# A change to a kernel

A Trainium2 kernel in Tile for eight cores. Each change is traced through the code before it is run; then its result is given, and at the end why.

## The inputs

From the reference program:

~~~python
D_MODEL = 1024
BATCH = 1
SEQ = 512
DEPTH = 2
D_MIX = D_MODEL
CA = D_MIX // 2
A_GROUPS = 8
CONV_WIDTH = 31
CB = D_MIX // 2
GB = 4
DB = CB // GB
CHUNK = 128
N_HEADS = 16
HEAD_DIM = D_MIX // N_HEADS
Q_BLOCK = 128
D_FF = 2816
N_EVEN = (DEPTH + 1) // 2
N_ODD = DEPTH // 2
EPS = 1e-6
kernel_name = "hybrid_conv_gmlp_stickbreaking_macaron"
_drawn_inputs = setup_float32
def setup_float32(seed: int = 0) -> dict:
    key = jax.random.key(0)
    ks = iter(jax.random.split(key, 32))
    f32 = jnp.float32
    def nrm(shape, fan_in):
        return jax.random.normal(next(ks), shape, f32) * (fan_in ** -0.5)
    def gain(shape):
        return 1.0 + 0.02 * jax.random.normal(next(ks), shape, f32)
    def bias(shape, s=0.02):
        return s * jax.random.normal(next(ks), shape, f32)
    return {
        "x": jax.random.normal(next(ks), (BATCH, SEQ, D_MODEL), f32),
        "g_ffn1": gain((DEPTH, D_MODEL)),
        "w_ffn1_gate": nrm((DEPTH, D_MODEL, D_FF), D_MODEL),
        "w_ffn1_up": nrm((DEPTH, D_MODEL, D_FF), D_MODEL),
        "w_ffn1_down": nrm((DEPTH, D_FF, D_MODEL), D_FF),
        "g_mix": gain((DEPTH, D_MODEL)),
        "w_in_ab": nrm((N_EVEN, D_MODEL, 2 * CA + 2 * CB), D_MODEL),
        "conv_w": nrm((N_EVEN, CONV_WIDTH, CA), CONV_WIDTH),
        "conv_b": bias((N_EVEN, CA)),
        "ln_a_g": gain((N_EVEN, CA)),
        "ln_a_b": bias((N_EVEN, CA)),
        "ln_v_g": gain((N_EVEN, GB, DB)),
        "ln_v_b": bias((N_EVEN, GB, DB)),
        "sp_w": nrm((N_EVEN, GB, CHUNK, CHUNK), CHUNK),
        "sp_b": 1.0 + bias((N_EVEN, GB, CHUNK), 0.1),
        "w_out_ab": nrm((N_EVEN, CA + CB, D_MODEL), CA + CB),
        "w_qkv": nrm((N_ODD, D_MODEL, 3 * D_MIX), D_MODEL),
        "w_o": nrm((N_ODD, D_MIX, D_MODEL), D_MIX),
        "g_ffn2": gain((DEPTH, D_MODEL)),
        "w_ffn2_gate": nrm((DEPTH, D_MODEL, D_FF), D_MODEL),
        "w_ffn2_up": nrm((DEPTH, D_MODEL, D_FF), D_MODEL),
        "w_ffn2_down": nrm((DEPTH, D_FF, D_MODEL), D_FF),
        "g_final": gain((D_MODEL,)),
    }
def setup_float32(seed=0):
    import zlib
    import numpy as np
    out = dict(_drawn_inputs(seed))
    spreads = {}
    factors = {'g_ffn1': 4.817,
     'g_mix': 2.753,
     'conv_b': 3.974,
     'ln_a_g': 7.214,
     'ln_a_b': 7.502,
     'ln_v_g': 7.275,
     'ln_v_b': 7.749,
     'g_ffn2': 6.987,
     'g_final': 2.824}
    for name, (base, spread) in spreads.items():
        noise = np.random.default_rng([zlib.crc32(name.encode()), seed]).standard_normal(out[name].shape)
        drawn = base * np.exp(spread * noise) if base else spread * noise
        out[name] = __import__('jax').numpy.asarray(drawn.astype(out[name].dtype))
    for name, factor in factors.items():
        out[name] = (out[name] * factor).astype(out[name].dtype)
    return out
def setup_inputs():
    return {k: jnp.asarray(v).astype(jnp.bfloat16) for k, v in setup_float32(0).items()}
~~~

## The kernel

This version passes the check below.

~~~python
from concourse import mybir
import concourse.bass as bass
from concourse.masks import make_identity
G = [list(range(8))]
BF = mybir.dt.bfloat16
F32 = mybir.dt.float32
ACT = mybir.ActivationFunctionType
ALU = mybir.AluOpType
AX = mybir.AxisListType
EPS = 1e-6
ALL8 = ("core_a", "core_b", "hbm")
def input_shard_spec():
    spec = {}
    for n in ("ffn1", "ffn2"):
        spec[f"w_{n}_gate"] = (None, None, ALL8)
        spec[f"w_{n}_up"] = (None, None, ALL8)
        spec[f"w_{n}_down"] = (None, ALL8, None)
    spec["conv_w"] = (None, None, ALL8)
    spec["conv_b"] = (None, ALL8)
    spec["ln_a_g"] = (None, ALL8)
    spec["ln_a_b"] = (None, ALL8)
    spec["ln_v_g"] = (None, ("core_a", "core_b"), "hbm")
    spec["ln_v_b"] = (None, ("core_a", "core_b"), "hbm")
    spec["sp_w"] = (None, ("core_a", "core_b"), None, None)
    spec["sp_b"] = (None, ("core_a", "core_b"), None)
    spec["w_o"] = (None, ALL8, None)
    return spec
def kernel(tc, ins, outs):
    nc = tc.nc
    out = outs[0]
    from contextlib import ExitStack
    ctx = ExitStack()
    with ctx:
        const = ctx.enter_context(tc.sbuf_pool(name="const", bufs=1))
        wp = ctx.enter_context(tc.sbuf_pool(name="wp", bufs=1))
        hp = ctx.enter_context(tc.sbuf_pool(name="hp", bufs=2))
        work = ctx.enter_context(tc.sbuf_pool(name="work", bufs=2))
        psm = ctx.enter_context(tc.psum_pool(name="psm", bufs=6))
        pst = ctx.enter_context(tc.psum_pool(name="pst", bufs=2))
        pid = nc.sync.partition_id()
        E_ = mybir.EngineType
        ctx.enter_context(tc.manual_schedule(engines={E_.PE, E_.Activation, E_.DVE, E_.Pool, E_.SP}))
        W = {}
        flat = {}
        queue = []
        def later(o, i):
            queue.append((o, i))
        def ffn_weights(n, l):
            t = wp.tile([128, 8704], BF, name=f"w_{n}_{l}")
            flat[n, l] = t
            g = t[:, 0:2816].rearrange("p (k f) -> p k f", k=8)
            u = t[:, 2816:5632].rearrange("p (k f) -> p k f", k=8)
            d = t[:, 5632:8704].rearrange("p (k f) -> p k f", k=3)
            W[n, l] = (g, u, d)
            gs = ins[f"w_{n}_gate"][l].rearrange("(k p) f -> p k f", p=128)
            us = ins[f"w_{n}_up"][l].rearrange("(k p) f -> p k f", p=128)
            ds_ = ins[f"w_{n}_down"][l]
            for q in range(2):
                later(g[:, 4 * q:4 * q + 4], gs[:, 4 * q:4 * q + 4])
                later(u[:, 4 * q:4 * q + 4], us[:, 4 * q:4 * q + 4])
            for q in range(3):
                w = min(128, 352 - 128 * q)
                later(d[0:w, q], ds_[128 * q:128 * q + w])
        def issue(n=1, after=None):
            for _ in range(min(n, len(queue))):
                o, i = queue.pop(0)
                dma = nc.sync.dma_start(out=o, in_=i)
                if after is not None:
                    tc.add_manual_dep(dma.ins, after.ins.name, mybir.DependencyInfo(mybir.DependencyClass.Sync, mybir.DependencyReason.DATA), reason="pace loads")
        warm = const.tile([128, 1], F32, name="warm")
        nc.vector.memset(warm[:], 0.0)
        nc.scalar.activation(warm[:], warm[:], ACT.Silu)
        vrowa = const.tile([16, 128], BF, name="vrowa")
        nc.scalar.dma_start(out=vrowa[:], in_=ins["g_ffn1"][:, :].rearrange("l (k p) -> (l k) p", p=128))
        xt = [const.tile([128, 1024], BF, name=f"xt{i}") for i in range(4)]
        def load_x(i):
            nc.sync.dma_start(out=xt[i][:], in_=ins["x"][0, i * 128:(i + 1) * 128, :])
        load_x(0)
        load_x(1)
        ffn_weights("ffn1", 0)
        issue(4)
        load_x(2)
        load_x(3)
        issue(3)
        xrow = const.tile([64, 1024], BF, name="xrow")
        for c in range(2):
            nc.sync.dma_start(out=xrow[32 * c:32 * c + 32], in_=ins["x"][0, bass.ds(pid * 32 + 256 * c, 32), :])
        vrow = const.tile([64, 128], BF, name="vrow")
        nc.vector.memset(vrow[:], 0.0)
        cbrow = const.tile([1, 64], BF, name="cbrow")
        spw = const.tile([128, 128], BF, name="spw")
        spb = const.tile([1, 128], BF, name="spb")
        lvg = const.tile([128, 64], BF, name="lvg")
        lvb = const.tile([128, 64], BF, name="lvb")
        def small_loads():
            nc.gpsimd.dma_start(out=vrow[0:16], in_=ins["g_mix"][:, :].rearrange("l (k p) -> (l k) p", p=128))
            nc.gpsimd.dma_start(out=vrow[16:32], in_=ins["g_ffn2"][:, :].rearrange("l (k p) -> (l k) p", p=128))
            nc.gpsimd.dma_start(out=vrow[32:40], in_=ins["g_final"][:].rearrange("(k p) -> k p", p=128))
            nc.gpsimd.dma_start(out=vrow[41:42, 0:64], in_=ins["ln_a_g"][:, :])
            nc.gpsimd.dma_start(out=vrow[42:43, 0:64], in_=ins["ln_a_b"][:, :])
            nc.gpsimd.dma_start(out=vrow[48:63, :], in_=ins["conv_w"][0, 0:30, :].rearrange("(k j) c -> k (j c)", j=2))
            nc.gpsimd.dma_start(out=vrow[63:64, 0:64], in_=ins["conv_w"][0, 30:31, :])
            nc.gpsimd.dma_start(out=cbrow[:], in_=ins["conv_b"][:, :])
            nc.gpsimd.dma_start(out=spw[:], in_=ins["sp_w"][0, 0])
            nc.gpsimd.dma_start(out=spb[:], in_=ins["sp_b"][0])
            nc.gpsimd.dma_start(out=lvg[:], in_=ins["ln_v_g"][0].to_broadcast([128, 64]))
            nc.gpsimd.dma_start(out=lvb[:], in_=ins["ln_v_b"][0].to_broadcast([128, 64]))
        win = wp.tile([128, 8, 320], BF, name="win")
        wi = ins["w_in_ab"][0].rearrange("(k p) f -> p k f", p=128)
        sib = nc.s_assert_within(pid + 1 - (pid % 2) * 2, 0, 7)
        for j, off in enumerate((pid * 64, pid * 64 + 512, pid * 64 + 1024, pid * 64 + 1536, sib * 64 + 1536)):
            later(win[:, :, 64 * j:64 * j + 64], wi[:, :, bass.ds(off, 64)])
        wout = wp.tile([128, 1024], BF, name="wout")
        for j in range(2):
            later(wout[64 * j:64 * j + 64], ins["w_out_ab"][0, bass.ds(pid * 64 + 512 * j, 64), :])
        ffn_weights("ffn2", 0)
        ffn_weights("ffn1", 1)
        wqkv = wp.tile([128, 8, 384], BF, name="wqkv")
        wq = ins["w_qkv"][0].rearrange("(k p) f -> p k f", p=128)
        for j in range(3):
            for q in range(2):
                later(wqkv[:, 4 * q:4 * q + 4, 128 * j:128 * j + 128], wq[:, 4 * q:4 * q + 4, bass.ds(pid * 128 + 1024 * j, 128)])
        wo = wp.tile([128, 1024], BF, name="wo")
        later(wo[:], ins["w_o"][0])
        ffn_weights("ffn2", 1)
        ones = const.tile([128, 128], BF, name="ones")
        nc.vector.memset(ones[:], 1.0)
        ident = const.tile([128, 128], BF, name="ident")
        make_identity(nc, ident[:])
        mhalf = const.tile([128, 2], F32, name="mhalf")
        nc.vector.memset(mhalf[:], -0.5)
        onesd = const.tile([128, 128], BF, name="onesd")
        nc.vector.memset(onesd[:], 1.0 / 1024.0)
        nones = const.tile([128, 128], BF, name="nones")
        nc.vector.memset(nones[:], -1.0)
        negm = const.tile([128, 128], BF, name="negm")
        nc.vector.memset(negm[:], 0.0)
        ntri = const.tile([128, 128], BF, name="ntri")
        identf = const.tile([32, 32], F32, name="identf")
        nc.vector.tensor_copy(out=identf[:], in_=ident[0:32, 0:32])
        apad = const.tile([128, 544], BF, name="apad")
        wps_ = psm.tile([128, 128], F32, name="mm", tag="mm")
        for i in range(22):
            nc.tensor.matmul(wps_[:], ones[:], ones[:], start=True, stop=True)
        veca = const.tile([128, 16], F32, name="veca")
        vps = pst.tile([128, 16], BF, name="st", tag="st")
        nc.tensor.transpose(vps[:], vrowa[:], ident[0:16, 0:16])
        nc.vector.tensor_copy(out=veca[:], in_=vps[:])
        for i in range(12):
            nc.tensor.matmul(wps_[:], ones[:], ones[:], start=True, stop=True)
        vec = const.tile([128, 64], F32, name="vec")
        gcol = {("ffn1", 0): veca[:, 0:8], ("ffn1", 1): veca[:, 8:16], ("mix", 0): vec[:, 0:8], ("mix", 1): vec[:, 8:16],
                ("ffn2", 0): vec[:, 16:24], ("ffn2", 1): vec[:, 24:32], "final": vec[:, 32:40]}
        lag, lab = vec[0:64, 41:42], vec[0:64, 42:43]
        dconv = const.tile([128, 16, 64], BF, name="dconv")
        wsT = const.tile([128, 128], BF, name="wsT")
        hT = [None, None]
        def first_norm(c):
            h = [hp.tile([128, 8, 4, 32], BF, name=f"h{c}{q}", tag=f"h{c}{q}") for q in range(2)]
            hT[c] = (h, None)
            dgs = []
            for j in range(2):
                x = xt[2 * c + j]
                rs = work.tile([128, 1], F32, name="rs0")
                if c == 0:
                    sq = work.tile([128, 1024], BF, name="sqx", bufs=1)
                    ss = work.tile([128, 1], F32, name="ss0")
                    nc.scalar.activation(sq[:], x[:], ACT.Square, accum_out=ss[:])
                    nc.vector.tensor_scalar(out=rs[:], in0=ss[:], scalar1=1.0 / 1024.0, scalar2=EPS, op0=ALU.mult, op1=ALU.add)
                else:
                    bst = work.tile([128, 2, 6], F32, name="bst0")
                    for i in range(2):
                        nc.vector.bn_stats(out=bst[:, i, :], in_=x[:, 512 * i:512 * i + 512])
                    mv = work.tile([128, 2], F32, name="bmv0")
                    nc.vector.bn_aggr(out=mv[:], in_=bst[:])
                    m2 = work.tile([128, 1], F32, name="m20")
                    nc.vector.scalar_tensor_tensor(out=m2[:], in0=mv[:, 0:1], scalar=mv[:, 0:1], in1=mv[:, 1:2], op0=ALU.mult, op1=ALU.add)
                    nc.vector.tensor_scalar_add(out=rs[:], in0=m2[:], scalar1=EPS)
                nc.gpsimd.tensor_tensor(out=rs[:], in0=rs[:], in1=mhalf[:, 0:1], op=ALU.pow)
                dgs.append(rs)
            yield
            g = gcol["ffn1", 0]
            for j in range(2):
                x = xt[2 * c + j]
                dg = work.tile([128, 128], BF, name="dg")
                nc.vector.tensor_scalar_mul(out=dg[:], in0=ident[:], scalar1=dgs[j][:])
                for q in range(2):
                    tp = psm.tile([128, 4, 128], F32, name="mm", tag="mm")
                    for k in range(4):
                        kk = 4 * q + k
                        nc.tensor.matmul(tp[:, k, :], x[:, kk * 128:(kk + 1) * 128], dg[:], start=(k == 0), stop=(k == 3), skip_group_check=True)
                    if q == 0:
                        nc.vector.tensor_tensor(out=h[q][:, 4 * j:4 * j + 4], in0=tp[:].rearrange("p k (r t) -> p r k t", t=32),
                                                in1=g[:, 0:4].unsqueeze(1).unsqueeze(3).to_broadcast([128, 4, 4, 32]), op=ALU.mult)
                    else:
                        for k in range(4):
                            nc.scalar.activation(h[q][:, 4 * j:4 * j + 4, k, :], tp[:, k, :].rearrange("p (r t) -> p r t", t=32), ACT.Copy, scale=g[:, 4 + k:5 + k])
                if j == 0:
                    yield
            yield
        xo = [const.tile([128, 8, 32], F32, name=f"xo{c}") for c in range(2)]
        def own_x():
            xps = psm.tile([128, 8, 64], BF, name="mm", tag="mm")
            for k in range(8):
                nc.tensor.transpose(xps[:, k, :], xrow[:, k * 128:(k + 1) * 128], ident[0:64, 0:64])
            for c in range(2):
                nc.vector.tensor_copy(out=xo[c][:], in_=xps[:, :, 32 * c:32 * c + 32])
        def more_constants():
            nc.gpsimd.memset(apad[:], 0.0)
            vps = pst.tile([128, 64], BF, name="st", tag="st")
            nc.tensor.transpose(vps[:], vrow[:], ident[0:64, 0:64])
            nc.vector.tensor_copy(out=vec[:], in_=vps[:])
            id2 = const.tile([128, 64], F32, name="id2")
            nc.vector.tensor_add(out=id2[:], in0=ident[:, 0:64], in1=ident[:, 64:128])
            nc.vector.tensor_scalar_mul(out=id2[:], in0=id2[:], scalar1=0.5)
            nc.gpsimd.tensor_tensor(out=dconv[:], in0=id2[:].unsqueeze(1).to_broadcast([128, 16, 64]),
                                    in1=vec[:, 48:64].unsqueeze(2).to_broadcast([128, 16, 64]), op=ALU.mult)
            wps = pst.tile([128, 128], BF, name="st", tag="st")
            nc.tensor.transpose(wps[:], spw[:], ident[:])
            nc.vector.tensor_copy(out=wsT[:], in_=wps[:])
            nc.gpsimd.affine_select(out=wsT[:], in_=wsT[:], compare_op=ALU.is_ge, fill=0.0, base=0,
                                    pattern=[[1, 128]], channel_multiplier=-1)
            nc.gpsimd.affine_select(out=ntri[:], in_=nones[:], compare_op=ALU.is_ge, fill=0.0, base=0,
                                    pattern=[[-1, 128]], channel_multiplier=1)
            nc.gpsimd.affine_select(out=negm[:], in_=negm[:], compare_op=ALU.is_gt, fill=-30000.0, base=0,
                                    pattern=[[1, 128]], channel_multiplier=-1)
        ownr = [None, None]
        def preload(func):
            nc.scalar.activation(warm[:], warm[:], func)
        def rhs_of(h, k):
            return h[k // 4][:, :, k % 4, :]
        def norm_steps(c, stage_recv, scale, gkey, own_r, on_pe, busy_act):
            x = xo[c]
            g = gcol[gkey]
            final = gkey == "final"
            sqs = []
            state = {}
            gather = ExitStack()
            def open_gather(outs, stream):
                state["cc"] = gather.enter_context(tc.collective(replica_groups=G, shared_outs=outs, sems=len(outs), stream=stream))
            def send(i, dst, src, every):
                cc = state["cc"]
                inc = cc.remote_dma_broadcast_einops(dst, src, remote_sem=cc.sems[i], repeat="R P F -> S P R F")
                cc.wait_inc(cc.sems[i], inc, acquire=[every])
            if final:
                xgs = []
            else:
                h = [hp.tile([128, 8, 4, 32], BF, name=f"h{c}{q}", tag=f"h{c}{q}") for q in range(2)]
                r = hp.tile([128, 8, 32], F32, name=f"r{c}", tag=f"r{c}")
            def piece(q):
                if q == 0 and not final:
                    open_gather([h[0][:], h[1][:], r[:]], f"ag{c}")
                xq = x[:, 4 * q:4 * q + 4, :]
                if on_pe:
                    ps = psm.tile([128, 128], F32, name="mm", tag="mm")
                    for R in range(8):
                        nc.tensor.matmul(ps[:], ident[:], stage_recv[q][:, R, :], start=(R == 0), stop=(R == 7))
                    red = ps[:].rearrange("p (m t) -> p m t", t=32)
                else:
                    rt = work.tile([128, 4, 32], F32, name=f"red{c}")
                    nc.vector.tensor_reduce(out=rt[:].rearrange("p m t -> p (m t)"), in_=stage_recv[q][:].rearrange("p r f -> p f r"), axis=AX.X, op=ALU.add)
                    red = rt[:]
                if own_r is None:
                    nc.vector.scalar_tensor_tensor(out=xq, in0=red, scalar=scale, in1=xq, op0=ALU.mult, op1=ALU.add)
                else:
                    rr = work.tile([128, 4, 32], F32, name=f"rr{c}")
                    nc.vector.scalar_tensor_tensor(out=rr[:], in0=red, scalar=scale, in1=own_r.unsqueeze(1).to_broadcast([128, 4, 32]), op0=ALU.mult, op1=ALU.mult)
                    nc.vector.tensor_tensor(out=xq, in0=rr[:], in1=xq, op=ALU.add)
                xg = work.tile([128, 4, 32], BF, name=f"xg{c}")
                nc.vector.tensor_tensor(out=xg[:], in0=xq, in1=g[:, 4 * q:4 * q + 4].unsqueeze(2).to_broadcast([128, 4, 32]), op=ALU.mult)
                sq = work.tile([128, 4, 32], BF, name=f"sq{c}")
                if on_pe and not final:
                    nc.vector.tensor_tensor(out=sq[:], in0=xq, in1=xq, op=ALU.mult)
                else:
                    nc.scalar.activation(sq[:], xq, ACT.Square)
                sqs.append(sq)
                if final:
                    xgs.append(xg)
                    return
                send(q, h[q][:].rearrange("p r m t -> p r (m t)"), xg[:].rearrange("p m t -> p (m t)"), h[q][:])
            def stats():
                sps = pst.tile([32, 1], F32, name="st", tag="st")
                for k in range(8):
                    nc.tensor.matmul(sps[:], sqs[k // 4][:, k % 4, :], onesd[:, 0:1], start=(k == 0), stop=(k == 7))
                ms = work.tile([32, 1], F32, name=f"ms{c}")
                nc.vector.tensor_scalar_add(out=ms[:], in0=sps[:], scalar1=EPS)
                nc.gpsimd.tensor_tensor(out=ms[:], in0=ms[:], in1=mhalf[0:32, 0:1], op=ALU.pow)
                state["ms"] = ms
                if final:
                    for q in range(2):
                        rows = psm.tile([32, 512], BF, name="mm", tag="mm")
                        for k in range(4):
                            nc.tensor.transpose(rows[:, k * 128:(k + 1) * 128], xgs[q][:, k, :], ident[:])
                        state[q] = rows
            def gather_rms():
                rps = pst.tile([128, 32], F32, name="st", tag="st")
                nc.tensor.matmul(rps[:], state["ms"][:].to_broadcast([32, 128]), identf[:], start=True, stop=True)
                rs = hp.tile([128, 32], F32, name=f"rsend{c}", tag=f"rsend{c}")
                if busy_act:
                    nc.vector.tensor_copy(out=rs[:], in_=rps[:])
                else:
                    nc.scalar.copy(out=rs[:], in_=rps[:])
                send(2, r[:], rs[:], r[:])
                gather.close()
                hT[c] = (h, r[:].rearrange("p r t -> p (r t)"))
                ownr[c] = rs[:]
            def gather_rows():
                every = flat[("ffn1", "ffn2")[c], 0][0:32, 0:8192].rearrange("p (q r f) -> p q r f", q=2, r=8)
                open_gather([every[:, 0], every[:, 1]], f"fin{c}")
                for q in range(2):
                    y = work.tile([32, 512], BF, name=f"y{q}")
                    if q == 0 and c == 1:
                        nc.scalar.activation(y[:], state[q][:], ACT.Copy, scale=state["ms"][:])
                    else:
                        nc.vector.tensor_scalar_mul(out=y[:], in0=state[q][:], scalar1=state["ms"][:])
                    send(q, every[:, q], y[:], every[:, q])
                gather.close()
                for q in range(2):
                    nc.sync.dma_start(out=out[0, 256 * c:256 * c + 256, 512 * q:512 * q + 512].rearrange("(r p) f -> p r f", p=32), in_=every[:, q])
            return [lambda: piece(0), lambda: piece(1), stats, gather_rows if final else gather_rms]
        def project_out(c, lhs, rhs, nk, recvs, done, dve=False):
            exchange = ExitStack()
            for q in range(2):
                recvs.append(hp.tile([128, 8, 128], BF, name=f"recv{c}{q}", tag=f"recv{c}{q}", bufs=1))
            for q in range(2):
                stage = hp.tile([128, 8, 4, 32], BF, name=f"stage{c}{q}", tag=f"stage{c}{q}", bufs=1)
                for m2 in range(2):
                    ps = psm.tile([128, 2, 256], F32, name="mm", tag="mm")
                    for k in range(nk):
                        for mm in range(2):
                            m = 4 * q + 2 * m2 + mm
                            last = nc.tensor.matmul(ps[:, mm, :], lhs(k, m), rhs(k), start=(k == 0 and mm == 0), stop=(k == nk - 1), skip_group_check=True)
                    o = stage[:, :, 2 * m2:2 * m2 + 2, :].rearrange("p s m t -> p m s t")
                    i = ps[:].rearrange("p m (s t) -> p m s t", t=32)
                    if dve == 2 or dve and m2 == 1:
                        nc.vector.tensor_copy(out=o, in_=i)
                    else:
                        nc.scalar.copy(out=o, in_=i)
                    if m2 == 0:
                        yield last
                if q == 0:
                    cc = exchange.enter_context(tc.collective(replica_groups=G, shared_outs=[t[:] for t in recvs], sems=2, stream=f"rs{c}"))
                recv = recvs[q]
                inc = cc.remote_dma_broadcast_einops(recv[:], stage[:].rearrange("p s m t -> p s (m t)"), remote_sem=cc.sems[q], rearrange="R P S F -> S P R F")
                cc.wait_inc(cc.sems[q], inc, acquire=[recv[:]])
                if q == 1:
                    exchange.close()
                    done.append(True)
                yield last
        def ffn(c, key, recvs, done):
            wg, wu, wd = W[key]
            acts = [None] * 3
            pss = {}
            sgs = {}
            def width(m):
                return 128 if m < 2 else 96
            for kind, m in (("g", 0), ("g", 1), ("u", 0), ("g", 2), ("u", 1), ("u", 2)):
                h, r = hT[c]
                mw = width(m)
                w = wg if kind == "g" else wu
                ps = psm.tile([128, 256], F32, name="mm", tag="mm")
                for k in range(8):
                    last = nc.tensor.matmul(ps[0:mw], w[:, k, m * 128:m * 128 + mw], rhs_of(h, k), start=(k == 0), stop=(k == 7))
                if kind == "g":
                    sg = work.tile([128, 256], F32, name=f"sg{c}{m}", bufs=1)
                    if r is None:
                        nc.scalar.activation(sg[0:mw], ps[0:mw], ACT.Silu)
                    else:
                        gn = work.tile([128, 256], F32, name="gn")
                        nc.vector.tensor_tensor(out=gn[0:mw], in0=ps[0:mw], in1=r[0:mw], op=ALU.mult)
                        nc.scalar.activation(sg[0:mw], gn[0:mw], ACT.Silu)
                        if key == ("ffn2", 1) and c == 1:
                            nc.gpsimd.tensor_tensor(out=sg[0:mw], in0=sg[0:mw], in1=r[0:mw], op=ALU.mult)
                    sgs[m] = sg
                else:
                    a = work.tile([128, 256], BF, name=f"act{c}{m}", bufs=1)
                    nc.vector.tensor_tensor(out=a[0:mw], in0=sgs[m][0:mw], in1=ps[0:mw], op=ALU.mult)
                    acts[m] = a
                yield last
            yield from project_out(c, lambda k, m: wd[0:width(k), k, m * 128:(m + 1) * 128], lambda k: acts[k][0:width(k)], 3, recvs, done)
        def token_major(ps, r, c):
            sb = work.tile([128, 256], BF, name=f"tmaj{c}")
            nc.vector.tensor_tensor(out=sb[:], in0=ps[:], in1=r, op=ALU.mult)
            tp = pst.tile([128, 2, 128], BF, name="st", tag="st")
            for j in range(2):
                nc.tensor.transpose(tp[:, j, :], sb[:, j * 128:(j + 1) * 128], ident[:])
            return tp
        def project_in(w, h):
            ps = psm.tile([128, 256], F32, name="mm", tag="mm")
            mw = w.shape[2]
            for k in range(8):
                last = nc.tensor.matmul(ps[0:mw], w[:, k, :], rhs_of(h, k), start=(k == 0), stop=(k == 7))
            return ps, last
        def conv_mixer(c, recvs, done):
            h, r = hT[c]
            c0 = 30 + 256 * c
            vg, last = project_in(win[:, :, 0:128], h)
            gn = work.tile([64, 256], F32, name="gnc")
            nc.vector.scalar_tensor_tensor(out=gn[:], in0=vg[64:128, :], scalar=0.5, in1=r[64:128], op0=ALU.mult, op1=ALU.mult)
            th = work.tile([64, 256], F32, name="th")
            nc.scalar.activation(th[:], gn[:], ACT.Tanh)
            val = work.tile([64, 256], F32, name="val")
            nc.vector.tensor_tensor(out=val[:], in0=vg[0:64, :], in1=r[0:64], op=ALU.mult)
            yield last
            vps, last = project_in(win[:, :, 192:320], h)
            yield last
            ups = psm.tile([128, 256], F32, name="mm", tag="mm")
            for k in range(8):
                last = nc.tensor.matmul(ups[64:128, :], win[:, k, 128:192], rhs_of(h, k), start=(k == 0), stop=(k == 7))
            nc.vector.scalar_tensor_tensor(out=apad[0:64, c0:c0 + 256], in0=th[:], scalar=1.0, in1=val[:], op0=ALU.add, op1=ALU.mult)
            nc.vector.scalar_tensor_tensor(out=apad[64:128, c0 - 1:c0 + 255], in0=th[:], scalar=1.0, in1=val[:], op0=ALU.add, op1=ALU.mult)
            yield last
            y = psm.tile([128, 2, 64], F32, name="mm", tag="mm")
            def conv(j):
                for kk in range(16):
                    t0 = 2 * kk + 256 * c + 128 * j
                    nc.tensor.matmul(y[:, j, :], apad[:, t0:t0 + 128], dconv[:, kk, :], start=(j == 0 and kk == 0), stop=False, skip_group_check=True)
                return nc.tensor.matmul(y[:, j, :], ones[0:1, :], cbrow[:], start=False, stop=True, skip_group_check=True)
            yield conv(0)
            stg = hp.tile([128, 8, 2, 6], F32, name=f"stg{c}", tag=f"stg{c}")
            gather = ExitStack()
            cc = gather.enter_context(tc.collective(replica_groups=G, shared_outs=[stg[:]], sems=1, stream=f"st{c}"))
            sb = work.tile([128, 256], BF, name="tmaj")
            nc.vector.tensor_tensor(out=sb[:], in0=vps[:], in1=r, op=ALU.mult)
            tp = pst.tile([128, 2, 128], BF, name="st", tag="st")
            for j in range(2):
                nc.tensor.transpose(tp[:, j, :], sb[:, j * 128:(j + 1) * 128], ident[:])
            st = work.tile([128, 2, 6], F32, name="bst")
            mv = work.tile([128, 2, 2], F32, name="bmv")
            for j in range(2):
                nc.vector.bn_stats(out=st[:, j], in_=tp[:, j, :])
            for j in range(2):
                nc.vector.bn_aggr(out=mv[:, j], in_=st[:, j])
            vr = work.tile([128, 2], F32, name="vr")
            nc.vector.tensor_scalar_add(out=vr[:], in0=mv[:, :, 1], scalar1=EPS)
            nc.gpsimd.tensor_tensor(out=vr[:], in0=vr[:], in1=mhalf[:], op=ALU.pow)
            yield last
            last = conv(1)
            sts = work.tile([128, 2, 6], F32, name="sts")
            for j in range(2):
                nc.vector.bn_stats(out=sts[:, j, :], in_=y[:, j, :])
            inc = cc.remote_dma_broadcast_einops(stg[:].rearrange("p r j s -> p r (j s)"), sts[:].rearrange("p j s -> p (j s)"), remote_sem=cc.sems[0], repeat="R P F -> S P R F")
            cc.wait_inc(cc.sems[0], inc, acquire=[stg[:]])
            gather.close()
            yield last
            mva = work.tile([128, 2, 2], F32, name="mva")
            for j in range(2):
                nc.vector.bn_aggr(out=mva[:, j], in_=stg[:, :, j, :])
            rn = work.tile([128, 2], F32, name="rn")
            nc.vector.tensor_scalar_add(out=rn[:], in0=mva[:, :, 1], scalar1=EPS)
            nc.gpsimd.tensor_tensor(out=rn[:], in0=rn[:], in1=mhalf[:], op=ALU.pow)
            yield last
            vb = work.tile([128, 2, 64], BF, name="vbf")
            for j in range(2):
                vn = work.tile([128, 64], F32, name=f"vn{j}")
                nc.vector.scalar_tensor_tensor(out=vn[:], in0=tp[:, j, 0:64], scalar=mv[:, j, 0:1], in1=lvg[:], op0=ALU.subtract, op1=ALU.mult)
                nc.vector.scalar_tensor_tensor(out=vb[:, j], in0=vn[:], scalar=vr[:, j:j + 1], in1=lvb[:], op0=ALU.mult, op1=ALU.add)
            us = work.tile([128, 256], F32, name="us")
            nc.vector.tensor_tensor(out=us[64:128], in0=ups[64:128], in1=r[64:128], op=ALU.mult)
            ab = work.tile([128, 256], BF, name=f"ab{c}", bufs=1)
            yield last
            spp = psm.tile([128, 256], F32, name="mm", tag="mm")
            for j in range(2):
                nc.tensor.matmul(spp[64:128, j * 128:(j + 1) * 128], vb[:, j], wsT[:], start=(j == 0), stop=False, skip_group_check=True)
                last = nc.tensor.matmul(spp[64:128, j * 128:(j + 1) * 128], ones[0:1, 0:64], spb[:], start=False, stop=True, skip_group_check=True)
            an = work.tile([128, 2, 64], BF, name="an")
            for j in range(2):
                nc.vector.tensor_scalar(out=an[:, j], in0=y[:, j, :], scalar1=mva[:, j, 0:1], scalar2=rn[:, j:j + 1], op0=ALU.subtract, op1=ALU.mult)
            nc.vector.tensor_tensor(out=ab[64:128], in0=us[64:128], in1=spp[64:128], op=ALU.mult)
            at = pst.tile([64, 2, 128], BF, name="st", tag="st")
            for j in range(2):
                last = nc.tensor.transpose(at[:, j, :], an[:, j], ident[:])
            nc.scalar.activation(ab[0:64], at[:].rearrange("p j t -> p (j t)"), ACT.Silu, bias=lab, scale=lag)
            yield last
            yield from project_out(c, lambda k, m: wout[:, m * 128:(m + 1) * 128], lambda k: ab[:], 1, recvs, done, dve=True)
        kT = const.tile([128, 512], BF, name="kT")
        vS = const.tile([128, 4, 128], BF, name="vS")
        def attention(c, recvs, done):
            h, r = hT[c]
            ps, last = project_in(wqkv[:, :, 128:256], h)
            nc.vector.tensor_tensor(out=kT[:, 256 * c:256 * c + 256], in0=ps[:], in1=r, op=ALU.mult)
            yield last
            qT = work.tile([128, 256], BF, name="qT")
            ps, last = project_in(wqkv[:, :, 0:128], h)
            nc.vector.scalar_tensor_tensor(out=qT[:], in0=ps[:], scalar=0.125, in1=r, op0=ALU.mult, op1=ALU.mult)
            yield last
            ps, last = project_in(wqkv[:, :, 256:384], h)
            sb = work.tile([128, 256], BF, name="tmaj")
            nc.vector.tensor_tensor(out=sb[:], in0=ps[:], in1=r, op=ALU.mult)
            yield last
            nb = 2 * c + 2
            lo = [128 if i == nb - 1 else 0 for i in range(nb)]
            sp = {}
            aa = {}
            def logits(hd, i2):
                p0 = 64 * hd
                t = psm.tile([128, 2, 256], F32, name="mm", tag="mm")
                for i in (2 * i2, 2 * i2 + 1):
                    zz = t[:, i % 2, :]
                    nc.tensor.matmul(zz[:, lo[i]:256], kT[p0:p0 + 64, i * 128:(i + 1) * 128], qT[p0:p0 + 64, lo[i]:256],
                                     start=(i % 2 == 0), stop=False, skip_group_check=True)
                    if i >= nb - 2:
                        d0 = 0 if i == nb - 2 else 128
                        nc.tensor.matmul(zz[:, d0:d0 + 128], ident[:], negm[:], start=False, stop=False, skip_group_check=True)
                return t
            for hd in range(2):
                for i2 in reversed(range(nb // 2)):
                    t = logits(hd, i2)
                    s = work.tile([128, 2, 256], BF, name=f"sp{c}{hd}{i2}", bufs=1)
                    for i in (2 * i2 + 1, 2 * i2):
                        if i == nb - 1 or i == nb - 2:
                            nc.scalar.activation(s[:, i % 2, lo[i]:256], t[:, i % 2, lo[i]:256], ACT.Softplus)
                        sp[i, hd] = s[:, i % 2, :]
                    if i2 != nb // 2 - 1:
                        nc.scalar.activation(s[:], t[:], ACT.Softplus)
                if hd == 0:
                    tp = pst.tile([128, 2, 128], BF, name="st", tag="st")
                    for j in range(2):
                        nc.tensor.transpose(tp[:, j, :], sb[:, j * 128:(j + 1) * 128], ident[:])
                    nc.vector.tensor_copy(out=vS[:, 2 * c:2 * c + 2, :], in_=tp[:])
                else:
                    if c == 1:
                        preload(ACT.Exp)
                yield last
            for hd in range(2):
                for i2 in reversed(range(nb // 2)):
                    t = logits(hd, i2)
                    a = work.tile([128, 2, 256], BF, name=f"at{hd}{i2}", bufs=1)
                    for i in (2 * i2 + 1, 2 * i2):
                        for j in range(i, nb):
                            last = nc.tensor.matmul(t[:, i % 2, lo[j]:256], (ntri if j == i else nones)[:], sp[j, hd][:, lo[j]:256],
                                                    start=False, stop=(j == nb - 1), skip_group_check=True)
                    for i in (2 * i2 + 1, 2 * i2):
                        if i == nb - 1 or i == nb - 2:
                            nc.scalar.activation(a[:, i % 2, lo[i]:256], t[:, i % 2, lo[i]:256], ACT.Exp)
                        aa[i, hd] = a[:, i % 2, :]
                    if i2 != nb // 2 - 1:
                        nc.scalar.activation(a[:], t[:], ACT.Exp)
                if hd == 1 and c == 1:
                    preload(ACT.Silu)
                yield last
            ops_ = psm.tile([128, 256], F32, name="mm", tag="mm")
            for hd in range(2):
                p0 = 64 * hd
                for i in range(nb):
                    last = nc.tensor.matmul(ops_[p0:p0 + 64, lo[i]:256], vS[:, i, p0:p0 + 64], aa[i, hd][:, lo[i]:256], start=(i == 0), stop=(i == nb - 1), skip_group_check=True)
            oT = work.tile([128, 256], BF, name="oT")
            nc.vector.tensor_copy(out=oT[:], in_=ops_[:])
            yield last
            yield from project_out(c, lambda k, m: wo[:, m * 128:(m + 1) * 128], lambda k: oT[:], 1, recvs, done, dve=True)
        stages = [
            (lambda c, rv, dn: ffn(c, ("ffn1", 0), rv, dn), 0.5, ("mix", 0)),
            (conv_mixer, 1.0, ("ffn2", 0)),
            (lambda c, rv, dn: ffn(c, ("ffn2", 0), rv, dn), 0.5, ("ffn1", 1)),
            (lambda c, rv, dn: ffn(c, ("ffn1", 1), rv, dn), 0.5, ("mix", 1)),
            (attention, 1.0, ("ffn2", 1)),
            (lambda c, rv, dn: ffn(c, ("ffn2", 1), rv, dn), 0.5, "final"),
        ]
        steps = [None, None]
        norms = [[], []]
        lastmm = [None]
        def half(c):
            for st, (fn, scale, gkey) in enumerate(stages):
                recvs = []
                done = []
                own = None
                it = fn(c, recvs, done)
                for last in it:
                    if own is None and st in (0, 2, 3, 5) and (st, c) != (5, 1):
                        own = ownr[c]
                    if done:
                        norms[c].extend(norm_steps(c, recvs, scale, gkey, own, (st, c) in ((0, 1), (1, 0), (3, 1), (4, 0), (5, 1)), (st, c) in ((3, 1), (4, 0))))
                    lastmm[0] = last
                    yield
        steps = [half(0), half(1)]
        def run(script):
            for ch in script:
                if ch in "AB":
                    next(steps["AB".index(ch)])
                elif ch in "ab":
                    norms["ab".index(ch)].pop(0)()
                elif ch == "L":
                    issue(1, lastmm[0])
        prep = first_norm(0)
        for _ in prep:
            pass
        issue(11)
        small_loads()
        prep = first_norm(1)
        run("A")
        next(prep)
        run("AAAAA")
        next(prep)
        next(prep)
        run("AA")
        own_x()
        run("A")
        more_constants()
        run("A")
        run("aBLBaBLBBaLBBaBBB")
        ffn_a = "bALAbALAALbAAbAAA"
        ffn_b = ffn_a.replace("A", "B").replace("b", "a")
        run("AbALbAbAbAABAABABAAAABBBaaBaBaBABBBB")
        run("bALbALAALbAAbAAA")
        run("aLBLBaBLBBLaBBaBBB")
        run("bLALAbALAALbAAbAAA")
        run("aLBLBaBLBBLaBBaBBB")
        preload(ACT.Softplus)
        run("AbAbAbAbALBBBBBLAABBAAAAABaBaaaBBB")
        run(ffn_a)
        run("L" * len(queue))
        run("aBBaBBBBaBBBBa")
        run("bbbb")
~~~

## The check

Each version is built for the chip and then run in the instruction-level simulator with its race detector on. The run must end, and the outputs must be finite and agree with the reference within bounds. A version can fail by a data race, a semaphore race, a deadlock, NaN or inf, wrong values, a read of memory that it has not written, or a refusal by the build. The simulator fills memory that was never written with NaN and refuses most reads of bytes that still belong to an earlier tile. Tile gives a tile its slot at its first write; tiles of one tag take their slots in the order in which the code first writes them, while other ready work may be reordered; a deadlock over slots is found when the kernel is built. The race detector takes semaphore waits and drains, with what follows from them, as order. Queue order serves between TensorE's matmuls and transposes, except in the row-tile case below; on another engine it does not order a compute instruction's write after an earlier compute instruction's read, whatever the distance. It also counts as data races, when nothing orders them, two engines on one PSUM bank and 32-partition quadrant, reads included; two matmuls from different row tiles of one tiling mode into one bank and quadrant; and two Pool instructions in which different Q7 cores both read or both write the same 16 partitions, the cores being counted from each operand's start partition. A wait on an engine's compute instruction covers its earlier compute instructions. Most reads of SBUF or PSUM bytes last written under another tensor's name are refused, padding included.

## Change 1, to the kernel above

~~~diff
--- before.py
+++ after.py
@@ -409,6 +409,8 @@
                 last = nc.tensor.matmul(ups[64:128, :], win[:, k, 128:192], rhs_of(h, k), start=(k == 0), stop=(k == 7))
             nc.vector.scalar_tensor_tensor(out=apad[0:64, c0:c0 + 256], in0=th[:], scalar=1.0, in1=val[:], op0=ALU.add, op1=ALU.mult)
             nc.vector.scalar_tensor_tensor(out=apad[64:128, c0 - 1:c0 + 255], in0=th[:], scalar=1.0, in1=val[:], op0=ALU.add, op1=ALU.mult)
+            sb = work.tile([128, 256], BF, name="tmaj")
+            nc.vector.tensor_tensor(out=sb[:], in0=vps[:], in1=r, op=ALU.mult)
             yield last
             y = psm.tile([128, 2, 64], F32, name="mm", tag="mm")
             def conv(j):
@@ -420,8 +422,6 @@
             stg = hp.tile([128, 8, 2, 6], F32, name=f"stg{c}", tag=f"stg{c}")
             gather = ExitStack()
             cc = gather.enter_context(tc.collective(replica_groups=G, shared_outs=[stg[:]], sems=1, stream=f"st{c}"))
-            sb = work.tile([128, 256], BF, name="tmaj")
-            nc.vector.tensor_tensor(out=sb[:], in0=vps[:], in1=r, op=ALU.mult)
             tp = pst.tile([128, 2, 128], BF, name="st", tag="st")
             for j in range(2):
                 nc.tensor.transpose(tp[:, j, :], sb[:, j * 128:(j + 1) * 128], ident[:])
@@ -525,7 +525,7 @@
             for hd in range(2):
                 for i2 in reversed(range(nb // 2)):
                     t = logits(hd, i2)
-                    a = work.tile([128, 2, 256], BF, name=f"at{hd}{i2}", bufs=1)
+                    a = work.tile([128, 2, 256], BF, name=f"at{c}{hd}{i2}", bufs=1)
                     for i in (2 * i2 + 1, 2 * i2):
                         for j in range(i, nb):
                             last = nc.tensor.matmul(t[:, i % 2, lo[j]:256], (ntri if j == i else nones)[:], sp[j, hd][:, lo[j]:256],
@@ -547,7 +547,7 @@
             oT = work.tile([128, 256], BF, name="oT")
             nc.vector.tensor_copy(out=oT[:], in_=ops_[:])
             yield last
-            yield from project_out(c, lambda k, m: wo[:, m * 128:(m + 1) * 128], lambda k: oT[:], 1, recvs, done, dve=True)
+            yield from project_out(c, lambda k, m: wo[:, m * 128:(m + 1) * 128], lambda k: oT[:], 1, recvs, done, dve=2 - c)
         stages = [
             (lambda c, rv, dn: ffn(c, ("ffn1", 0), rv, dn), 0.5, ("mix", 0)),
             (conv_mixer, 1.0, ("ffn2", 0)),
@@ -569,16 +569,22 @@
                     if own is None and st in (0, 2, 3, 5) and (st, c) != (5, 1):
                         own = ownr[c]
                     if done:
-                        norms[c].extend(norm_steps(c, recvs, scale, gkey, own, (st, c) in ((0, 1), (1, 0), (3, 1), (4, 0), (5, 1)), (st, c) in ((3, 1), (4, 0))))
+                        norms[c].extend(norm_steps(c, recvs, scale, gkey, own, (st, c) in ((0, 1), (1, 0), (1, 1), (3, 1), (4, 0), (4, 1), (5, 1)), (st, c) in ((3, 1), (4, 0))))
                     lastmm[0] = last
                     yield
         steps = [half(0), half(1)]
+        def fill(n):
+            ps = psm.tile([128, 128], F32, name="mm", tag="mm")
+            for _ in range(n):
+                nc.tensor.matmul(ps[:], ones[:], ones[:], start=True, stop=True)
         def run(script):
             for ch in script:
                 if ch in "AB":
                     next(steps["AB".index(ch)])
                 elif ch in "ab":
                     norms["ab".index(ch)].pop(0)()
+                elif ch == "F":
+                    fill(20)
                 elif ch == "L":
                     issue(1, lastmm[0])
         prep = first_norm(0)
@@ -597,17 +603,15 @@
         run("A")
         more_constants()
         run("A")
-        run("aBLBaBLBBaLBBaBBB")
-        ffn_a = "bALAbALAALbAAbAAA"
-        ffn_b = ffn_a.replace("A", "B").replace("b", "a")
-        run("AbALbAbAbAABAABABAAAABBBaaBaBaBABBBB")
-        run("bALbALAALbAAbAAA")
-        run("aLBLBaBLBBLaBBaBBB")
-        run("bLALAbALAALbAAbAAA")
-        run("aLBLBaBLBBLaBBaBBB")
+        run("aBLBaBLBBLBaBaBBB")
+        run("AbALbAbAbAABAABFABAAAABBBaaBaBaBABBBB")
+        run("ALAbALbALAbAbAAA")
+        run("aLBLBaBLBBLBaBaBBB")
+        run("bLALAbALAALAbAbAAA")
+        run("aLBLBaBLBBLBaBaBBB")
         preload(ACT.Softplus)
-        run("AbAbAbAbALBBBBBLAABBAAAAABaBaaaBBB")
-        run(ffn_a)
+        run("ALbAbAbAbALBBBBBLAABBAAAAABaBaaaBBB")
+        run("ALAbAbALAAbAbAAA")
         run("L" * len(queue))
         run("aBBaBBBBaBBBBa")
         run("bbbb")
~~~

### Trace

1. The hunks in order.
 - `conv_mixer`: `sb` (work tag `tmaj`, two slots of 512 B) and its DVE read of `vps` move from step 5 to the end of step 3.
 - `attention`: tags `at{hd}{i2}` become `at{c}{hd}{i2}`, one slot of 1024 B each.
 - `project_out` of attention: `dve=2 - c`.
 - `norm_steps`: (1,1) and (4,1) become `on_pe`, so each piece takes an `mm` bank, and `sq` goes to DVE.
 - `fill`/`F`: one `mm` tile written by 20 matmuls, read by nobody.
 - The scripts: norm steps, `L` and `F` are re-placed.

2. Does every script still match the generators? `ffn` yields 6+4=10, `conv_mixer` 9+4=13, `attention` 3+2+2+1+4=12; each norm has 4 steps.
 - "aBLBaBLBBLBaBaBBB": 10 B, 4 a.
 - "AbALbAbAbAABAABFABAAAABBBaaBaBaBABBBB": 14 A (13 conv plus ffn2 step 1), 13 B, 4 b, 4 a. The 4 a all come before A14, and the 4 b before the first B.
 - "ALAbALbALAbAbAAA": 9 A, which with that earlier step makes 10; 4 b.
 - "aLBLBaBLBBLBaBaBBB" (twice): 10 B, 4 a.
 - "bLALAbALAALAbAbAAA": 10 A, 4 b.
 - "ALbAbAbAbALBBBBBLAABBAAAAABaBaaaBBB": A 5+2+5=12, B 5+2+1+1+3=12, 4 b before the first B, 4 a.
 - "ALAbAbALAAbAbAAA": 10 A, 4 b. "aBBaBBBBaBBBBa" then finds A's final norm filled and B at its last ffn.
 No `pop(0)` meets an empty list, and every `hT[c]` is set by `gather_rms` before the stage that reads it.

3. Is a weight read before its `L` has issued the load? The queue holds win 5, wout 2, ffn2_0 7, ffn1_1 7, wqkv 6, wo 1, ffn2_1 7 = 35. `issue(11)` leaves 24: three `d` pieces, 7, 6, 1, 7. The `L` counts by script are 3, 1, 3, 4, 4, 4, 3, 2, running 3, 4, 7, 11, 15, 19, 22, 24.
 - ffn2_0 `d` needs 3: met before A14.
 - ffn1_1 needs 10 before the fifth script: 11 issued.
 - wqkv and wo need 17 before attention: 19 issued.
 - ffn2_1 gate and up need 21 before the last A script: 22 issued, which includes `d` piece 0.
 - `d` pieces 1 and 2 come with the `L` after A1 and the `L` after A4, while `wd` is first read at A7.
 All 24 are issued and each precedes its reader. The manual dependency points at `lastmm[0]`, a matmul written earlier, so SP never waits on something later.

4. Can the moved `sb` read or hold something wrongly? At step 3 `vps` was completed by the eight matmuls of step 2; `r` was already read by `val` in step 1. The product is the only reader of `vps`, so its bank comes free at step 3 instead of step 5. `sb` is read by `nc.tensor.transpose(tp[:, j, :], sb[:, j * 128:(j + 1) * 128], ident[:])` in step 5. With A3 to A5 over before B3, each of the two `tmaj` slots is free in time. DVE reads the `vps` bank while PE may write `ups`, another tile and therefore another bank.

5. Does `F` or the new `on_pe` starve the six `mm` slots? The second script, live tiles only:
 - A1 vg is read in the step; b pieces 0 and 1 are read in the piece; A2 vps lives to A3; A3 ups to A8; A4 y to A9.
 - B1 vg goes at once; B2 vps lives to B3; then `F`. At `F`, ups of A went at A8; live are y of A and vps of B, so `F` makes three. Its tile has no reader, and its last accessors are PE matmuls that precede A9's `spp`.
 - A9 spp and y are read out; B3 ups lives to B8. A10 to A13 take one tile each, copied out in their own step.
 - B4 y lives to B9. The two `a` pieces after B6 add one at a time to ups and y: three or four live.
 In this region, at most about four of six are held.

6. A question follows: between B's `ups` and the `a` pieces lie A10, A11, A12, A13, y. Counting from ups, piece 0 is the sixth tile after it and would want its slot if slots rotated strictly, with ups unread until B8. Tile allocates from a free pool, and those A10 to A13 tiles are released earlier, so a free slot exists. `F` stands before B's `ups` and does not change this distance.

7. `st`, two slots: `tp` of B lives B5 to B8, with `stats` of a in between (read at once) and `gather_rms` after B8. In A's conv, `stats` and `gather_rms` of b come before A5, so `tp` meets nothing up to A8. In the ffn scripts only the norms use `st`, one tile at a time. No circular wait is left.

8. The new `on_pe` cases in detail. `nc.tensor.matmul(ps[:], ident[:], stage_recv[q][:, R, :], start=(R == 0), stop=(R == 7))` sums eight received [128,128] BF blocks into 512 B of fp32, one bank. The wait is `cc.wait_inc(cc.sems[q], inc, acquire=[recv[:]])`, written before the norm. For st 1 and 4 `own_r` is None, so `xq` gets scale 1.0, with `red` the only PSUM operand of that DVE instruction; the Trainium skill's PSUM page permits one. The first matmul starts with `start=True` in its own bank, clearing only that bank's bits. `sq` on DVE squares SBUF `xq` and is read by `stats` through `sqs`; tag `sq1` has two slots for two pieces. For both cases `busy_act` stays False, so `rs` is copied by ACT as before. The values match the reduction up to rounding.

9. Do the norms' collectives now overlap `rs{c}` badly? In the first script the fourth `a` (which closes `ag0`) precedes B8, which opens `rs1`. In "ALAbALbALAbAbAAA" the A's are steps 2 to 10 and the fourth b stands before step 8, which opens `rs0`. The fifth, sixth and last ffn scripts also put the fourth norm step between steps 7 and 8. All cores run the same text, and each send depends on earlier text only.

10. `a` tiles: c=0 writes `at000` and `at010`; c=1 writes four. For the diagonal pair ACT fills `lo[i]:256`, and the output matmul reads `aa[i, hd][:, lo[i]:256]`, exactly that; for c=1, i2=0 the whole tile is written. Growth is two tags, 2 KiB. A rough sum gives wp 83 KiB, const 21, hp 38, work about 50, some 192 of about 208 KiB: room remains.

11. `dve == 2 or dve and m2 == 1`: c=0 gives 2, every copy on DVE; c=1 gives 1, as formerly with True. Both halves of `stage` (m2 0 and 1) are written before the send. DVE may read PSUM and write bf16 to SBUF.

12. Pool instructions: only their places move (`ms` pow on partitions 0–31, others from partition 0), so the cores match their own partitions throughout.

13. Nothing found closes against the version. The riskiest access is PE's new read of `recv` together with an extra `mm` bank in (1,1) and (4,1): the `acquire=[recv[:]]` wait orders the read, and step 5's live count leaves slots. The next risk is late loads, closed by the counts of step 3. The forecast is a pass; the remaining doubt is how the collective helper treats the shifted interleaving, whose code is not printed.

Verdict before the run: it passes the check (chance of passing: 88 in 100).

### Result

The version passed the check.

## Why change 1 passed

A near version read memory that it had not written, or went out of bounds:

~~~text
concourse.bass_interp.WorkerFailure: Worker process crashed during simulation: 1 (exit code 1), 2 (exit code 1), 3 (exit code 1), 4 (exit code 1), 5 (exit code 1), 6 (exit code 1), 7 (exit code 1), 8 (exit code 1)
Worker 1 raised RuntimeError: Attempt to read data for sbuf tensor w_ffn2_1_176 (id: 26) accessed memory that's uninitialized
(The other workers' errors are in this exception's `raised`, and on stderr.)
~~~

From that version to this one:

~~~diff
--- before.py
+++ after.py
@@ -611,5 +611,5 @@
         run("aLBLBaBLBBLBaBaBBB")
         preload(ACT.Softplus)
-        run("AbAbAbAbALBBBBBLAABBAAAAABaBaaaBBB")
+        run("ALbAbAbAbALBBBBBLAABBAAAAABaBaaaBBB")
         run("ALAbAbALAAbAbAAA")
         run("L" * len(queue))
~~~

The riskiest place is load pacing. `issue(11)` leaves 24 of the 35 queued loads, and each `L` issues one. The scripts' `L` counts, 3, 1, 3, 4, 4, 4, 3, 2, reach exactly 24. The last seven loads are `ffn_weights("ffn2", 1)`, ending with the three `d` pieces. The new `run("ALAbAbALAAbAbAAA")` has two `L`, where the old `ffn_a` had three. The `L` that now follows the first `A` of `run("ALbAbAbAbALBBBBBLAABB...")` makes up the difference: 22 loads are issued before the last A script, and its two `L`, after A1 and A4, issue `d` pieces 1 and 2. `project_out` first reads `wd` at A7.

Without that `L`, as in the near version, only 23 are issued by A7. Piece 2, the 24th, is left to `run("L" * len(queue))`, written after the A script. The matmul for k=2 in `project_out` then reads columns of the ffn2 layer 1 tile that nothing has written. The message names that tensor, `w_ffn2_1_176`, as uninitialized; it does not name the instruction, but piece 2 is the only part of that tile's loads still missing at A7, and this matmul is its only reader before the flush. The rule, from the code and the message: a load's `L` must stand before the first read of its bytes, since Tile can only order a read after a write that the code has already issued.

On a chip. No chip run of this version is shown, and a pass in the simulator leaves that open.

The trace in hindsight. The forecast was right. Step 3 decided it: the counts 3, 1, 3, 4, 4, 4, 3, 2 and the total of 24 recount correctly, and it placed the last two `d` pieces before A7, the very margin that the near version lacks. Step 9 is false where it says "last ffn scripts also put the fourth norm step between steps 7 and 8": in the literally last one, "aBBaBBBBaBBBBa", the fourth `a` follows B10; the words hold for "ALAbAbALAAbAbAAA". Step 6 rested on free-pool slot choice rather than rotation; the build's success settles that no slot deadlock arose. Step 2 is inexact where it says that every `hT[c]` is set by `gather_rms`: for the first ffn it is set by `first_norm`. Step 13 is wrong to rest the extra `mm` bank of (1,1) and (4,1) on step 5: that step counts only the second script, whose pieces belong to (0,1) and (1,0), while the new ones run in `run("ALAbALbALAbAbAAA")` and `run("ALAbAbALAAbAbAAA")`; the trace did not count those, and only the build's success covers them. Step 13's doubt about the unprinted collective helper is settled for the simulator only.

To carry over. When a change moves or drops paced load commands in an issue script, recount the loads issued up to each weight's first read, piece by piece, because a final flush placed after that read does not help.
